# Last expert pair and kernel tail: split weight loads, residual summed in PSUM, final norm by halves

A Trainium2 kernel in raw Bass, reviewed for correctness before it was run.

## The reference

~~~python
import jax, jax.numpy as jnp
from jax import lax
import numpy as np
D_MODEL = 1024
BATCH = 1
SEQ = 512
DEPTH = 1
D_POOL = D_MODEL // 2
POOL_WINDOWS = (2, 4, 8, 16)
POOL_GROUP = D_POOL // len(POOL_WINDOWS)
D_GLA_V = D_MODEL // 2
GLA_HEADS = 4
GLA_DK = (D_GLA_V // 2) // GLA_HEADS
GLA_DV = D_GLA_V // GLA_HEADS
GLA_RANK = 16
GATE_NORM = 16.0
GLA_CHUNK = 64
D_IN = D_POOL + 2 * GLA_HEADS * GLA_DK + 2 * D_GLA_V + 2 * GLA_RANK
N_EXPERTS = 32
N_GROUPS = 4
EXPERTS_PER_GROUP = N_EXPERTS // N_GROUPS
TOP_K = 2
D_FF = 512
MOE_BLOCK = 512
EPS = 1e-6
kernel_name = "hybrid_pool_gla_groupmoe_adaln_encoder"
def rms_norm(x):
    xf = x.astype(jnp.float32)
    y = xf * lax.rsqrt(jnp.mean(xf * xf, axis=-1, keepdims=True) + EPS)
    return y.astype(x.dtype)
def pool_mixer(u, w_pool, pool_scale):
    bn, sn, _ = u.shape
    uf = u.astype(jnp.float32)
    pos = jnp.arange(sn)
    outs = []
    for gi, w in enumerate(POOL_WINDOWS):
        ug = uf[..., gi * POOL_GROUP:(gi + 1) * POOL_GROUP]
        csum = jnp.concatenate([jnp.zeros((bn, 1, POOL_GROUP), jnp.float32), jnp.cumsum(ug, axis=1)], axis=1)
        lo = jnp.clip(pos - w // 2, 0, sn - 1)
        hi = jnp.clip(pos - w // 2 + w - 1, 0, sn - 1)
        cnt = (hi - lo + 1).astype(jnp.float32)[None, :, None]
        outs.append((csum[:, hi + 1] - csum[:, lo]) / cnt - ug)
    pooled = jnp.stack(outs, axis=2).astype(u.dtype)
    y = jnp.einsum('bsgc,gcd->bsgd', pooled, w_pool)
    return y.reshape(bn, sn, D_POOL) * pool_scale
def gla_chunked(q, k, v, loga, strict):
    bn, hn, sn, dk = q.shape
    dv = v.shape[-1]
    nc = sn // GLA_CHUNK
    q = q.reshape(bn, hn, nc, GLA_CHUNK, dk)
    k = k.reshape(bn, hn, nc, GLA_CHUNK, dk)
    v = v.reshape(bn, hn, nc, GLA_CHUNK, dv)
    b = jnp.cumsum(loga.reshape(bn, hn, nc, GLA_CHUNK, dk), axis=3)
    qe = q * jnp.exp(b)
    ke = k * jnp.exp(-b)
    mask = jnp.tril(jnp.ones((GLA_CHUNK, GLA_CHUNK), bool), -1 if strict else 0)
    att = jnp.where(mask, jnp.einsum('bhnid,bhnjd->bhnij', qe, ke), 0.0)
    o = jnp.einsum('bhnij,bhnjv->bhniv', att, v)
    b_last = b[..., -1:, :]
    upd = jnp.einsum('bhncd,bhncv->bhndv', k * jnp.exp(b_last - b), v)
    decay = jnp.exp(b_last[..., 0, :])
    def step(state, inp):
        u_n, g_n = inp
        return g_n[..., None] * state + u_n, state
    _, s_before = lax.scan(step, jnp.zeros((bn, hn, dk, dv), jnp.float32),
                           (jnp.moveaxis(upd, 2, 0), jnp.moveaxis(decay, 2, 0)))
    s_before = jnp.moveaxis(s_before, 0, 2)
    o = o + jnp.einsum('bhncd,bhndv->bhncv', qe, s_before)
    return o.reshape(bn, hn, sn, dv)
def gla_mixer(q, k, v, g, r_f, r_b, w_gk_up, b_gk, norm_g):
    bn, sn, _ = q.shape
    def heads(t, d):
        return t.reshape(bn, sn, GLA_HEADS, d).transpose(0, 2, 1, 3).astype(jnp.float32)
    qh = heads(q, GLA_DK) * (GLA_DK ** -0.5)
    kh = heads(k, GLA_DK)
    vh = heads(v, GLA_DV)
    la_f = heads(jax.nn.log_sigmoid((r_f @ w_gk_up[0] + b_gk[0]).astype(jnp.float32)) / GATE_NORM, GLA_DK)
    la_b = heads(jax.nn.log_sigmoid((r_b @ w_gk_up[1] + b_gk[1]).astype(jnp.float32)) / GATE_NORM, GLA_DK)
    flip = lambda t: jnp.flip(t, axis=2)
    o = gla_chunked(qh, kh, vh, la_f, False) + flip(gla_chunked(flip(qh), flip(kh), flip(vh), flip(la_b), True))
    o = o * lax.rsqrt(jnp.mean(o * o, axis=-1, keepdims=True) + EPS) * norm_g.astype(jnp.float32)
    o = o.transpose(0, 2, 1, 3).reshape(bn, sn, D_GLA_V).astype(q.dtype)
    return o * jax.nn.silu(g)
def moe_ffn(h, w_router, b_router, w1, w3, w2):
    bn, sn, d = h.shape
    t = bn * sn
    ht = h.reshape(t, d)
    s = jax.nn.sigmoid(jnp.dot(ht.astype(jnp.float32), w_router.astype(jnp.float32)))
    sel = (s + b_router.astype(jnp.float32)).reshape(t, N_GROUPS, EXPERTS_PER_GROUP)
    g_idx = jnp.argmax(lax.top_k(sel, TOP_K)[0].sum(-1), axis=-1)
    in_grp = jnp.take_along_axis(sel, g_idx[:, None, None], axis=1)[:, 0]
    _, loc = lax.top_k(in_grp, TOP_K)
    e_idx = (g_idx[:, None] * EXPERTS_PER_GROUP + loc).astype(jnp.int32)
    gw = jnp.take_along_axis(s, e_idx, axis=1)
    gw = gw / jnp.sum(gw, axis=-1, keepdims=True)
    n_assign = t * TOP_K
    flat_e = e_idx.reshape(n_assign)
    flat_w = gw.reshape(n_assign).astype(h.dtype)
    flat_tok = jnp.arange(n_assign, dtype=jnp.int32) // TOP_K
    order = jnp.argsort(flat_e)
    sorted_e = flat_e[order]
    counts = jnp.bincount(flat_e, length=N_EXPERTS).astype(jnp.int32)
    padded = (counts + MOE_BLOCK - 1) // MOE_BLOCK * MOE_BLOCK
    pad_end = jnp.cumsum(padded)
    pad_start = pad_end - padded
    start = jnp.cumsum(counts) - counts
    dest = pad_start[sorted_e] + jnp.arange(n_assign, dtype=jnp.int32) - start[sorted_e]
    n_blocks = -(-n_assign // MOE_BLOCK) + N_EXPERTS
    rows = n_blocks * MOE_BLOCK
    row_tok = jnp.full((rows,), t, jnp.int32).at[dest].set(flat_tok[order])
    row_w = jnp.zeros((rows,), h.dtype).at[dest].set(flat_w[order])
    blk_e = jnp.minimum(jnp.searchsorted(pad_end, jnp.arange(n_blocks, dtype=jnp.int32) * MOE_BLOCK, side='right'),
                        N_EXPERTS - 1)
    x_pad = jnp.concatenate([ht, jnp.zeros((1, d), h.dtype)], axis=0)
    def block_ffn(args):
        e, tok, wt = args
        xb = x_pad[tok]
        hid = jax.nn.silu(xb @ w1[e]) * (xb @ w3[e])
        return (hid @ w2[e]) * wt[:, None]
    ys = lax.map(block_ffn, (blk_e, row_tok.reshape(n_blocks, MOE_BLOCK), row_w.reshape(n_blocks, MOE_BLOCK)))
    out = jnp.zeros((t + 1, d), h.dtype).at[row_tok].add(ys.reshape(rows, d))
    return out[:t].reshape(bn, sn, d)
def setup_inputs(seed: int = 0) -> dict:
    key = jax.random.key(seed)
    ks = jax.random.split(key, 20)
    f32 = jnp.float32
    nrm = lambda k, shape, scale: jax.random.normal(k, shape, f32) * scale
    L, D = DEPTH, D_MODEL
    return {
        "x": nrm(ks[0], (BATCH, SEQ, D), 1.0),
        "c": nrm(ks[1], (BATCH, D), 1.0),
        "w_mod": nrm(ks[2], (L, D, 6 * D), 0.5 * D ** -0.5),
        "b_mod": nrm(ks[3], (L, 6 * D), 0.02),
        "w_in": nrm(ks[4], (L, D, D_IN), D ** -0.5),
        "w_pool": nrm(ks[5], (L, len(POOL_WINDOWS), POOL_GROUP, POOL_GROUP), POOL_GROUP ** -0.5),
        "pool_scale": 1.0 + nrm(ks[6], (L, D_POOL), 0.02),
        "w_gk_up": nrm(ks[7], (L, 2, GLA_RANK, GLA_HEADS * GLA_DK), GLA_RANK ** -0.5),
        "b_gk": nrm(ks[8], (L, 2, GLA_HEADS * GLA_DK), 0.1),
        "gla_norm_g": 1.0 + nrm(ks[9], (L, GLA_DV), 0.02),
        "w_out": nrm(ks[10], (L, D, D), D ** -0.5),
        "w_router": nrm(ks[11], (D, N_EXPERTS), D ** -0.5),
        "b_router": nrm(ks[12], (N_EXPERTS,), 0.01),
        "w1": nrm(ks[13], (L, N_EXPERTS, D, D_FF), D ** -0.5),
        "w3": nrm(ks[14], (L, N_EXPERTS, D, D_FF), D ** -0.5),
        "w2": nrm(ks[15], (L, N_EXPERTS, D_FF, D), D_FF ** -0.5),
        "final_g": 1.0 + nrm(ks[16], (D,), 0.02),
    }
def reference(x, c, w_mod, b_mod, w_in, w_pool, pool_scale, w_gk_up, b_gk, gla_norm_g, w_out,
              w_router, b_router, w1, w3, w2, final_g):
    split_at = np.cumsum([D_POOL, GLA_HEADS * GLA_DK, GLA_HEADS * GLA_DK, D_GLA_V, D_GLA_V, GLA_RANK]).tolist()
    c_act = jax.nn.silu(c)
    for l in range(DEPTH):
        mod = (c_act @ w_mod[l] + b_mod[l])[:, None, :]
        sh1, sc1, g1, sh2, sc2, g2 = jnp.split(mod, 6, axis=-1)
        h = rms_norm(x) * (1.0 + sc1) + sh1
        z = h @ w_in[l]
        u_pool, q, k, v, g, r_f, r_b = jnp.split(z, split_at, axis=-1)
        y_pool = pool_mixer(u_pool, w_pool[l], pool_scale[l])
        y_gla = gla_mixer(q, k, v, g, r_f, r_b, w_gk_up[l], b_gk[l], gla_norm_g[l])
        mix = jnp.concatenate([y_pool, y_gla], axis=-1) @ w_out[l]
        x = x + g1 * mix
        h = rms_norm(x) * (1.0 + sc2) + sh2
        x = x + g2 * moe_ffn(h, w_router, b_router, w1[l], w3[l], w2[l])
    return rms_norm(x) * final_g
_drawn_inputs = setup_inputs
def setup_inputs(seed=0):
    import zlib
    import numpy as np
    out = dict(_drawn_inputs(seed))
    spreads = {}
    factors = {'pool_scale': 5.452, 'b_gk': 4.255, 'gla_norm_g': 4.331, 'final_g': 2.869}
    for name, (base, spread) in spreads.items():
        noise = np.random.default_rng([zlib.crc32(name.encode()), seed]).standard_normal(out[name].shape)
        drawn = base * np.exp(spread * noise) if base else spread * noise
        out[name] = __import__('jax').numpy.asarray(drawn.astype(out[name].dtype))
    for name, factor in factors.items():
        out[name] = (out[name] * factor).astype(out[name].dtype)
    return out
~~~

## The kernel before

This version passed the check below.

Parts that the change does not touch are left out, as marked.

~~~python
from contextlib import ExitStack
import numpy as np
import concourse.bass as bass
from concourse import mybir
F32 = mybir.dt.float32
F32R = mybir.dt.float32r
BF16 = mybir.dt.bfloat16
I32 = mybir.dt.int32
ALU = mybir.AluOpType
ACT = mybir.ActivationFunctionType
AX_X = mybir.AxisListType.X
P = 128
D = 1024
S = 512
KD = D // P
NT = S // P
DG = 512
WINDOWS = (2, 4, 8, 16)
HEADS, DK, DV = 4, 64, 128
RANK = 16
CHUNK = 64
NCH = S // CHUNK
GATE_NORM = 16.0
E_N, G_N, EPG = 32, 4, 8
DFF = 512
KF = DFF // P
EPS = 1e-6
CAP = 64
PAIRS = E_N // 2
ROUNDS = S // CAP
UNIT = 4096
SLOTS = 8
PRE_SLOTS = 4
UPP = 6
XPAIR = 3
XUNITS = 3
XTRA = S * 2 // CAP
HALVES_FIRST = (0, 2, 4, 6, 1, 3, 5, 7)
AHEAD = 2
BUFS = 4
SC = dict(c=(0, 8), bmod=(8, 24), pscale=(24, 28), bgk=(28, 32), ng=(32, 33), eps=(33, 34))
SC_N = 34
CP = dict(ident=(0, 128), iota=(128, 192), off=(192, 200), tok=(200, 204), quarter=(204, 205))
CP_N = 205
CT = dict(reset=(0, 512), ones=(512, 640), sel=(640, 768), lower=(768, 896), fold=(896, 928))
CT_N = 928
CM_N = 256
CE_N = 2 * 26
def pool_offsets():
    out, at, ed = [], 0, 0
    for w in WINDOWS:
        out.append((at, w // 2, ed))
        at += S + w - 1
        ed += w - 1
    return out, at, ed
POOL_AT, POOL_N, EDGE_N = pool_offsets()
# ... lines 57 to 83 left out
JOBS = ([f"xT{k}" for k in range(4)] + ["mr0", "xT4", "xT5", "mr2", "xT6", "xT7", "mcol0", "mr1", "mr3", "mcol1"]
# ... lines 85 to 95 left out
JOB = {n: i for i, n in enumerate(JOBS)}
assert len(JOB) == len(JOBS)
STREAM = dict(m0=0, m2=1, u=2, m1=3, m3=0, qk=1, v=3, g=0, m4=2, m5=1, m6=3, m7=0, m8=2, m9=1, m10=3, m11=0, wo0=2, wo1=1)
NAMES = list(STREAM)
def arrival(name):
    return [n for n in NAMES if STREAM[n] == STREAM[name]].index(name) + 1
SPLIT = ["u", "qk", "v", "g", "wo0", "wo1"]
DEPTH = 4
LAST_JOB = ["u3", "k1", "v3", "g3", "wo03", "wo13"]
OUT_SCALAR = (["mr0", "mr2", "mr1", "mr3"]
# ... lines 106 to 111 left out
OUT_VECTOR = ([f"xT{k}" for k in range(KD)] + ["mcol0", "mcol1"] + [f"v{i}" for i in range(4)] + [f"mb{i}" for i in range(4, 8)]
# ... lines 113 to 117 left out
PRE_USES = [list(STREAM.values()).count(i) for i in range(SLOTS)]
def build(nc, A, out, g2_row, x1_row):
    ctx = ExitStack()
    with ctx:
        def sb(name, shape, dt=F32):
            return ctx.enter_context(nc.sbuf_tensor(name, shape, dt))
        def sem(name):
            return ctx.enter_context(nc.semaphore(name))
# ... lines 126 to 135 left out
        YA = SLOTS * UNIT + 4 * UNIT
# ... lines 137 to 189 left out
        rankm = take(NT * (E_N + 2)).rearrange("p (t e) -> p t e", t=NT)
        gwt = take(NT * (E_N + 2)).rearrange("p (t e) -> p t e", t=NT)
        pair_cols = take(NT * 4).rearrange("p (t e c) -> p t e c", t=NT, e=2)
        w_slot = take(BUFS)
        row_of = take(BUFS).bitcast(I32)
        extra_e = take(XTRA).bitcast(I32)
        extra_r = take(XTRA).bitcast(I32)
        extra_n = take(2).bitcast(I32)
        modc = take(16)
        cs = take(KD)
        ssq = take(NT)
        table_in = take(1)
        rstd = take(NT)
        b_rt = take(E_N)
        rank_pair = take(NT * 2).rearrange("p (t e) -> p t e", t=NT)
        decay = take(4 * NCH).rearrange("p (a c) -> p a c", a=4)
        scr = ring[:, 6:SLOTS, :].rearrange("p a n -> p (a n)")
        q_s = scr[:, 0:1024].rearrange("p (a t) -> p a t", a=2)
        k_s = scr[:, 1024:2048].rearrange("p (a t) -> p a t", a=2)
        v_s = scr[:, 2048:4096].rearrange("p (t c) -> p t c", t=NT)
        g_s = scr[:, 4096:6144].rearrange("p (h t) -> p h t", h=HEADS)
        up = scr[:, 4096:4096 + POOL_N]
        modr = scr[:, 4096:6144]
        base = 4096 + POOL_N
        ct = scr[:, base:base + CT_N + EDGE_N]
        reset, ones, sel, lower, fold = (ct[:, a:b] for a, b in CT.values())
        edge = ct[:, CT_N:CT_N + EDGE_N]
        base += CT_N + EDGE_N
        ta, tb = spread[:, 2 * D:2 * D + 528], scr[:, base:base + 528]
        rst = tb[:, 0:512]
        base += 528
# ... lines 221 to 258 left out
        bank = [ctx.enter_context(nc.psum_tensor(f"bank{i}", [P, 512], F32)) for i in range(8)]
        def sems(names):
            return [sem(n) for n in names.split()]
        landed = [sem(f"landed{i}") for i in range(SLOTS)]
# ... lines 263 to 270 left out
        pads_zero, pooled, neg_abs, gate_exp, softplus, b_ready = sems("pads_zero pooled neg_abs gate_exp softplus b_ready")
        exp_ready, qe_ready, kd_ready, att_zero = sems("exp_ready qe_ready kd_ready att_zero")
        ss_done, ss_root, rst_ready, cat_ready, mix_scaled, h2_scaled, h2_ready, lgt_done, lgt_out, chosen = sems(
            "ss_done ss_root rst_ready cat_ready mix_scaled h2_scaled h2_ready lgt_done lgt_out chosen")
        g2_saved, g2_in, rows_zero, moe_init = sems("g2_saved g2_in rows_zero moe_init")
        rank_cols, p_ready, gath, turned, xg_ready, pt_psum, pt_ready, w_ready = sems(
            "rank_cols onehot_ready gathered turned xg_ready pt_psum pt_ready w_ready")
        a_done, sil_ready, hid_ready, t_done, hidt_ready = sems(
            "up_done sil_ready hid_ready hid_transposed hidt_ready")
        y_done, yf_ready, yh_ready, yl_ready, c_done, acc_done = sems(
            "down_done yf_ready yh_ready yl_ready combined acc_done")
        listed, x_weights, x_cols, x_hot, x_gath, x_rows, x_turn, x_xg, x_up, x_sil, x_hid = sems(
            "extra_listed extra_weights extra_cols extra_hot extra_gathered extra_rows_ready extra_turned extra_xg extra_up extra_silu extra_hid")
        x_t, x_ht, x_down, x_yf, x_yh, x_yl, x_c, x_end, lists_chain = sems(
            "extra_transposed extra_hidt extra_down extra_yf extra_yh extra_yl extra_combined extra_end lists_chain")
        fin_table, tail_in, fin_ssq, fin_std, fin_rec, fin, stored = sems(
            "fin_table tail_in fin_ssq fin_std fin_rec fin stored")
        block = ctx.enter_context(nc.Block())
        w_mod, w_in, w_out = A["w_mod"][0], A["w_in"][0], A["w_out"][0]
        def rows(w):
            return w.rearrange("(k p) n -> p k n", p=P)
        def unit(slot, k):
            return ring[:, slot, :].rearrange("p (k n) -> p k n", k=k)
        def pre_source(name):
            if name[0] == "m":
                i = int(name[1:])
                return rows(w_mod)[:, :, i * 512:(i + 1) * 512]
            if name[:2] == "wo":
                i = int(name[2:])
                return rows(w_out)[:, :, i * 512:(i + 1) * 512]
            i = dict(u=0, qk=1, v=2, g=3)[name]
            return rows(w_in)[:, :, i * 512:(i + 1) * 512]
        UNITS, XUNIT = [], []
        for p_ in range(PAIRS):
            UNITS += [(p_, k_) for k_ in range(UPP)]
            if p_ == XPAIR:
                XUNIT = list(range(len(UNITS), len(UNITS) + XUNITS))
                UNITS += [(None, k_) for k_ in range(XUNITS)]
        FIRST = [UNITS.index((p_, 0)) for p_ in range(PAIRS)]
# ... lines 310 to 321 left out
        def read_out(eng, name):
            if name in OUT_SCALAR:
                eng.wait_ge(out_scalar, OUT_SCALAR.index(name) + 1)
            else:
                eng.wait_ge(out_vector, OUT_VECTOR.index(name) + 1)
        def further_rounds(eng, extra_round):
            blocks = eng.value_load(extra_n[0:1, 0:1], min_val=0, max_val=XTRA)
# ... lines 329 to 344 left out
        def _(sp):
            x_r = A["x"][0].rearrange("(t p) n -> p t n", p=P)
            sp.dma_start(cols, A["cols"]).then_inc(cols_in, 16)
            for t in range(NT):
                sp.dma_start(x1[:, t, :], x_r[:, t, :]).then_inc(x_in[t], 16)
            for name, slot in STREAM.items():
                if arrival(name) > 1:
                    used_up(sp, [n for n in NAMES if STREAM[n] == slot][arrival(name) - 2])
                sp.dma_start(unit(slot, KD), pre_source(name)).then_inc(landed[slot], 16)
            def expert_unit(n):
                slot = n % SLOTS
                pair, k = UNITS[n]
                e = 2 * pair + k % 2
                w, kk = ((w1_r, KD), (w3_r, KD), (w2_r, KF))[k // 2]
                sp.dma_start(unit(slot, kk), w[:, e, :, :]).then_inc(landed[slot], 16)
            sp.wait_ge(g2_saved, 16)
            for n in (3, 0, 2, 1, 4, 5, 6, 7):
                if n < PRE_SLOTS:
                    used_up(sp, [m for m in NAMES if STREAM[m] == n][-1])
                elif n == PRE_SLOTS:
                    sp.wait_ge(job_done, JOB["wo13"] + 1)
                    sp.dma_start(g2b[:, :], g2_row.to_broadcast([P, D])).then_inc(g2_in, 16)
                expert_unit(n)
            sp.wait_ge(moe_init, 1)
            sp.wait_ge(listed, 1)
            blocks_ahead = sp.value_load(extra_n[0:1, 1:2], min_val=AHEAD, max_val=XTRA + AHEAD)
            def slot_used_up(n):
                p, k = UNITS[n]
                if p is None:
                    sp.wait_ge(x_down if k == 2 else x_up, blocks_ahead)
                elif k < 4:
                    sp.wait_ge(a_done, 2 * p + (1 + k // 2))
                else:
                    sp.wait_ge(y_done, 2 * p + 2)
            def extra_units(j):
                e = sp.value_load(extra_e[0:1, bass.ds(j, 1)], min_val=0, max_val=E_N - 1)
                if not isinstance(j, int):
                    sp.wait_ge(x_down, j + AHEAD)
                for n, w, kk in zip(XUNIT, (w1_r, w3_r, w2_r), (KD, KD, KF)):
                    src = w[:, bass.ds(e, 1), :, :].rearrange("p e k n -> p (e k) n")
                    sp.dma_start(unit(n % SLOTS, kk), src).then_inc(x_weights, 16)
            for n in range(SLOTS, len(UNITS)):
                slot_used_up(n - SLOTS)
                if n not in XUNIT:
                    expert_unit(n)
                elif n == XUNIT[-1]:
                    further_rounds(sp, extra_units)
            sp.wait_ge(y_done, 2 * (PAIRS - 1))
            sp.dma_start(tail_fg, A["final_g"].rearrange("(a n) -> a n", a=1).to_broadcast([P, D])).then_inc(tail_in, 16)
            out_r = out[0].rearrange("(t p) n -> p t n", p=P)
            for t in range(NT):
                sp.wait_ge(fin, t + 1)
                sp.dma_start(out_r[:, t, :], acc[:, t, :]).then_inc(stored, 16)
            sp.wait_ge(stored, 16 * NT)
        def h2_tile(eng, t):
            eng.wait_ge(h2_ready, t + 1)
        def partial_bank(t):
            return bank[JOB[f"hT{t // 2}{t % 2}"] % 8]
        @block.tensor
        def _(pe):
            mm = nc.tensor.matmul
            todo = iter(JOBS)
            def start(name):
# ... lines 408 to 587 left out
            def norms_spread():
                pe.wait_ge(rst_ready, 1)
                for h in range(HEADS):
                    b = norm_banks[h]
                    r_ = slice(32 * h, 32 * h + 32)
                    mm(b[:, :], sel[r_, :], rst[r_, :], start=True, stop=True, tile_position=(32 * h, 0)).then_inc(job_done, 1)
            def cat_parts(k):
                pe.wait_ge(cat_hi_ready, k + 1)
# ... lines 596 to 654 left out
            pe.wait_ge(chosen, 1)
            for t in range(NT):
                for u in range(t + 1):
                    last = mm(b[:, t * E_N:(t + 1) * E_N], lower_b if u == t else ones_b, chosen_b[:, u, :],
                              start=u == 0, stop=u == t)
            last.then_inc(job_done, 1)
            b = start("cnt")
            for u in range(NT):
                last = mm(b[:, 0:E_N], ones_b, chosen_b[:, u, :], start=u == 0, stop=u == NT - 1)
            last.then_inc(job_done, 1)
            pe.wait_ge(out_vector, len(OUT_VECTOR))
            pe.wait_ge(out_scalar, len(OUT_SCALAR))
            A1, A3, TB, Y0, Y1, G0, G1, CA = bank
            SUM_BANKS = (TB, CA, Y0, Y1)
            EXTRA_BANKS = (TB, CA, A1, A3, G0, G1, Y1, Y0)
            def turn_rows():
                by_k = xg_rows[:, :].rearrange("s (p k) -> s k p", k=KD)
                for k in range(KD):
                    g = (G0, G1)[k // 4]
                    last = nc.tensor.transpose(g[:, (k % 4) * P:(k % 4 + 1) * P], by_k[:, k, :], ident)
                    if k % 4 == 3:
                        last.then_inc(turned, 1)
            def turn_hid():
                by_k = hid.rearrange("s (p k) -> s k p", k=KF)
                for k in range(KF):
                    last = nc.tensor.transpose(TB[:, k * P:(k + 1) * P], by_k[:, k, :], ident)
                return last
            def slots_to_partitions():
                for e in range(2):
                    for t in range(NT):
                        mm(A1[e * CAP:(e + 1) * CAP, 0:2], onehot[:, t, e * CAP:(e + 1) * CAP],
                           pair_cols[:, t, e, :], start=t == 0, stop=t == NT - 1)
                for t in range(NT):
                    last = nc.tensor.transpose(CA[:, t * P:(t + 1) * P], onehot[:, t, :], ident)
                return last
            def up_product(n0, xb, w):
                bk = (A1, A3)[w]
                for k in range(KD):
                    for e in range(2):
                        n = n0 + 2 * w + e
                        last = mm(bk[e * CAP:(e + 1) * CAP, :], xb[:, k, e * CAP:(e + 1) * CAP],
                                  unit(n % SLOTS, KD)[:, k, :], start=k == 0, stop=k == KD - 1)
                return last
            def down_half(n0, hf):
                bk = (Y0, Y1)[hf]
                for k in range(KF):
                    for e in range(2):
                        n = n0 + 4 + e
                        last = mm(bk[e * CAP:(e + 1) * CAP, :], hid_t[:, k, e * CAP:(e + 1) * CAP],
                                  unit(n % SLOTS, KF)[:, k, hf * 512:(hf + 1) * 512],
                                  start=k == 0, stop=k == KF - 1)
                return last
            def combine_group(g, buf, hi, lo, bk):
                t, hf = g // 2, g % 2
                c = slice(hf * 512, (hf + 1) * 512)
# ... lines 710 to 718 left out
            def extra_turn():
# ... lines 720 to 722 left out
                return last
            def extra_up_product(xb):
                for j in range(4):
                    for kh in range(2):
# ... lines 727 to 749 left out
            pe.wait_ge(p_ready, 2)
            pe.wait_ge(pt_ready, 1)
            pe.wait_ge(w_ready, 1)
            slots_to_partitions().then_inc(pt_psum, 1)
            turn(0)
            def pair(p):
# ... lines 756 to 759 left out
                def weights(k):
                    for e in range(2):
                        n = n0 + 2 * k + e
                        pe.wait_ge(landed[n % SLOTS], landed_at(n))
                def combine(groups):
                    for g in groups:
                        if g >= 4:
                            pe.wait_ge(acc_done, 8 * p - 8 + (g - 3))
                        combine_group(g, (p - 1) % BUFS, y_hi, y_lo, SUM_BANKS[g % 4]).then_inc(c_done, 1)
                pe.wait_ge(xg_ready, 2 * p + 2)
                pe.wait_ge(w_ready, p + 1 + min(to_come, 1))
                if before:
                    pe.wait_ge(sil_ready, p)
                weights(0)
                up_product(n0, xg[:, p % 2], 0).then_inc(a_done, 1)
                if before:
                    pe.wait_ge(yl_ready, 2 * p)
                    pe.wait_ge(pt_ready, p + 1 + min(to_come, 1))
                    pe.wait_ge(hidt_ready, p)
                    combine(range(4))
                    pe.wait_ge(hid_ready, p)
                weights(1)
                up_product(n0, xg[:, p % 2], 1).then_inc(a_done, 1)
                if before:
                    combine(range(4, 8))
                    pe.wait_ge(acc_done, 8 * p - 8 + 5)
                pe.wait_ge(hid_ready, p + 1)
                turn_hid().then_inc(t_done, 1)
                if nxt > 1:
                    pe.wait_ge(p_ready, p + 3)
                    if before:
                        pe.wait_ge(acc_done, 8 * p - 8 + 6)
                    else:
                        pe.wait_ge(pt_ready, 2)
                    pe.wait_ge(sil_ready, p + 1)
                    slots_to_partitions().then_inc(pt_psum, 1)
                if nxt > 0:
                    turn(p + 1)
                weights(2)
                if before:
                    pe.wait_ge(acc_done, 8 * p)
                pe.wait_ge(hidt_ready, p + 1)
                for hf in range(2):
                    down_half(n0, hf).then_inc(y_done, 1)
            def extra_round(j):
                p = XPAIR
                xb, buf = xg[:, p % 2], (p + 3) % BUFS
                pe.wait_ge(xg_ready, 2 * p + 4)
                pe.wait_ge(pt_ready, p + 3)
                pe.wait_ge(w_ready, p + 3)
                pe.wait_ge(x_hot, j + 1)
                extra_gather()
                slots_to_partitions().then_inc(x_gath, 1)
                pe.wait_ge(x_rows, j + 1)
                extra_turn().then_inc(x_turn, 1)
                pe.wait_ge(x_xg, j + 1)
                pe.wait_ge(x_weights, 48 * j + 48)
                extra_up_product(xb).then_inc(x_up, 1)
                pe.wait_ge(x_hid, j + 1)
                turn_hid().then_inc(x_t, 1)
                pe.wait_ge(x_ht, j + 1)
                pe.wait_ge(yl_ready, 2 * p + 2)
                extra_down_product().then_inc(x_down, 1)
                pe.wait_ge(x_yl, j + 1)
                for i, g in enumerate(HALVES_FIRST):
                    extra_combine_group(g, buf, EXTRA_BANKS[i]).then_inc(x_c, 1)
                pe.wait_ge(x_end, j + 1)
            pe.wait_ge(listed, 1)
            for p in range(PAIRS):
                pair(p)
                if p == XPAIR:
                    further_rounds(pe, extra_round)
            pe.wait_ge(pt_ready, PAIRS)
            pe.wait_ge(sil_ready, PAIRS)
            for i, g in enumerate(HALVES_FIRST):
                if i % 4 == 0:
                    pe.wait_ge(yl_ready, 2 * PAIRS - 1 + i // 4)
                combine_group(g, (PAIRS - 1) % BUFS, y_hi, y_lo, EXTRA_BANKS[i]).then_inc(c_done, 1)
        def part_free(eng, c):
            if c >= DEPTH:
                u, k = divmod(c - DEPTH, KD)
                if k < KD - 1:
                    eng.wait_ge(chunk_used, (KD - 1) * u + k + 1)
                else:
                    eng.wait_ge(job_done, JOB[LAST_JOB[u]] + 1)
        def wo_part_free(eng, c):
            hf, k = divmod(c - 4 * KD, KD)
            if hf == 0:
                eng.wait_ge(job_done, JOB["g3"] + 1)
            elif k < KD - 1:
                eng.wait_ge(chunk_used, (KD - 1) * 4 + k + 1)
            else:
                eng.wait_ge(job_done, JOB["wo03"] + 1)
# ... lines 853 to 856 left out
        def _(act):
            a = nc.scalar.activation
            act.dma_start(cp, A["const_keep"]).then_inc(ident_in, 16)
            act.wait_ge(cols_in, 16)
            a(cs, col["c"], ACT.Silu).then_inc(cs_ready, 1)
            for t in range(NT):
                act.wait_ge(x_in[t], 16)
                a(xn[:, t, :], x1[:, t, :], ACT.Square, accum_out=ssq[:, t:t + 1]).then_inc(ssq_ready, 1)
                act.wait_ge(ssq_ready, t + 1)
                a(rstd[:, t:t + 1], ssq[:, t:t + 1], ACT.Sqrt, bias=col["eps"], scale=1.0 / D).then_inc(std_ready, 1)
            def mod_copy(i):
                b = full(act, f"mr{i}")
# ... lines 869 to 880 left out
            def mixed(k):
                read_out(act, f"xT{k}")
                a(h_raw[:, k, :], h_raw[:, k, :], ACT.Identity, bias=modc[:, k:k + 1],
                  scale=modc[:, 8 + k:9 + k]).then_inc(h_mixed, 1)
            mod_copy(0)
            mod_copy(2)
# ... lines 887 to 917 left out
            for i, name in enumerate(("q0", "q1", "k0", "k1")):
                b = full(act, name)
                dst = (q_s, q_s, k_s, k_s)[i][:, i % 2, :]
                a(dst, b[:, :], ACT.Copy, scale=DK ** -0.5 if i < 2 else 1.0).then_inc(out_scalar, 1)
            for i in range(4):
                b = full(act, f"gk{i}")
                a(la[:, i // 2, i % 2, :], b[:, :], ACT.Identity, bias=col["bgk"][:, i:i + 1]).then_inc(out_scalar, 1)
            high_parts(20, 22)
            for i in range(4):
# ... lines 927 to 982 left out
            def row_norm(t):
                read_out(act, f"wo1{t}")
                if t == 2:
                    a(h2t[:, :, 3 * P:4 * P], x1[:, t, :].rearrange("p (k n) -> p k n", k=KD), ACT.Square,
                      accum_out=ssq[:, t:t + 1]).then_inc(ssq_ready, 1)
                else:
                    a(h2[:, t, :], x1[:, t, :], ACT.Square, accum_out=ssq[:, t:t + 1]).then_inc(ssq_ready, 1)
                act.wait_ge(ssq_ready, NT + t + 1)
                a(rstd[:, t:t + 1], ssq[:, t:t + 1], ACT.Sqrt, bias=col["eps"], scale=1.0 / D).then_inc(std_ready, 1)
            def partial_sums(t):
                act.wait_ge(lgt_done, t + 1)
                c = slice(t * P, (t + 1) * P)
                nc.scalar.copy(logits_t[:, c], partial_bank(t)[:, 0:P]).then_inc(lgt_out, 1)
            def rows_turned(t):
                h2_tile(act, t)
                act.dma_start(x1_row[t * P:(t + 1) * P, :], h2[:, t, :]).then_inc(h2_saved, 16)
                for hf in range(2):
                    b = full(act, f"hT{t}{hf}")
# ... lines 1001 to 1020 left out
            def take_slots(q, buf):
                act.wait_ge(pt_psum, q + 1)
                nc.scalar.copy(slot_tok[:, buf, :], CA[:, :]).then_inc(pt_ready, 1)
            def turned_rows(q, buf):
                for hf in range(2):
                    act.wait_ge(turned, 2 * q + hf + 1)
                    take_turned(buf, hf).then_inc(xg_ready, 1)
            act.wait_ge(moe_init, 1)
            for q in range(2):
                take_slots(q, q)
            turned_rows(0, 0)
            def pair(p):
                to_come = PAIRS - 1 - p
                act.wait_ge(a_done, 2 * p + 1)
                if p > 0:
                    act.wait_ge(hid_ready, p)
                a(sil, A1[:, :], ACT.Silu).then_inc(sil_ready, 1)
                act.wait_ge(t_done, p + 1)
                nc.scalar.copy(hid_t.rearrange("p k s -> p (k s)"), TB[:, :]).then_inc(hidt_ready, 1)
                if to_come > 1:
                    take_slots(p + 2, (p + 2) % BUFS)
                if to_come > 0:
                    turned_rows(p + 1, (p + 1) % 2)
                for hf in range(2):
                    c = slice(hf * 512, (hf + 1) * 512)
                    act.wait_ge(yf_ready, 2 * p + 1 + hf)
                    nc.scalar.copy(y_hi[:, c], y_raw[:, c]).then_inc(yh_ready, 1)
            def extra_round(j):
                p = XPAIR
                buf = (p + 3) % BUFS
                act.wait_ge(x_gath, j + 1)
                nc.scalar.copy(extra_rows[:, :], G0[:, :]).then_inc(x_rows, 1)
                nc.scalar.copy(slot_tok[:, buf, :], CA[:, :])
                nc.scalar.copy(w_slot[:, buf:buf + 1], A1[:, 0:1])
                act.wait_ge(x_turn, j + 1)
                nc.scalar.copy(xg[:, p % 2, 0:4, :].rearrange("p k s -> p (k s)"), G1[:, :]).then_inc(x_xg, 1)
                act.wait_ge(x_up, j + (AHEAD + 1))
                a(sil[0:CAP, :], A1[CAP:2 * CAP, :], ACT.Silu).then_inc(x_sil, 1)
                act.wait_ge(x_t, j + 1)
                nc.scalar.copy(hid_t.rearrange("p k s -> p (k s)"), TB[:, :]).then_inc(x_ht, 1)
                act.wait_ge(x_yf, j + 1)
                nc.scalar.copy(extra_y_hi[:, :], extra_y_raw[:, :]).then_inc(x_yh, 1)
            act.wait_ge(listed, 1)
            for p in range(PAIRS):
                pair(p)
                if p == XPAIR:
                    further_rounds(act, extra_round)
            a(rstd[:, 0:1], col["eps"], ACT.Sqrt).then_inc(fin_table, 1)
            act.wait_ge(fin_table, 1)
            for t in range(NT):
                act.wait_ge(acc_done, 8 * (PAIRS - 1) + HALVES_FIRST.index(2 * t + 1) + 1)
                a(h2[:, t, :], acc[:, t, :], ACT.Square, accum_out=ssq[:, t:t + 1]).then_inc(fin_ssq, 1)
                act.wait_ge(fin_ssq, t + 1)
                a(rstd[:, t:t + 1], ssq[:, t:t + 1], ACT.Sqrt, bias=col["eps"], scale=1.0 / D).then_inc(fin_std, 1)
        @block.vector
        def _(dve):
            v = nc.vector
            n_chain = [0]
            def link(ins):
                n_chain[0] += 1
                ins.then_inc(vector_chain, 1)
                dve.wait_ge(vector_chain, n_chain[0])
            dve.wait_ge(cs_ready, 1)
            v.tensor_copy(cb, cs.unsqueeze(2).to_broadcast([P, KD, 32])).then_inc(cb_ready, 1)
            for t in range(NT):
                dve.wait_ge(std_ready, t + 1)
                link(v.reciprocal(rstd[:, t:t + 1], rstd[:, t:t + 1]))
                v.tensor_scalar(xn[:, t, :], x1[:, t, :], rstd[:, t:t + 1], None, ALU.mult).then_inc(xn_ready, 1)
            for k in range(KD):
                b = full(dve, f"xT{k}")
                v.tensor_copy(h_raw[:, k, :], b[:, :]).then_inc(out_vector, 1)
            def mod_cols(half):
                b = full(dve, f"mcol{half}")
                sh, sc = slice(4 * half, 4 * half + 4), slice(8 + 4 * half, 12 + 4 * half)
                v.tensor_tensor(modc[:, sh], b[:, sh], col["bmod"][:, sh], ALU.add)
                v.scalar_tensor_tensor(modc[:, sc], b[:, sc], 1.0, col["bmod"][:, sc], ALU.add, ALU.add).then_inc(out_vector, 1)
            def low_weights(c0, c1):
                for c in range(c0, c1):
# ... lines 1099 to 1131 left out
            for i in range(4):
# ... lines 1133 to 1137 left out
                else:
                    ins = v.tensor_tensor_scan(t[:, ::-1], reset, y[:, ::-1], 0.0, ALU.mult, ALU.add)
                ins.then_inc(b_ready, 1)
            low_weights(24, 28)
            for t in range(NT):
# ... lines 1143 to 1300 left out
            SUM_BANKS = (TB, CA, Y0, Y1)
            EXTRA_BANKS = (TB, CA, A1, A3, G0, G1, Y1, Y0)
# ... lines 1303 to 1313 left out
            def slot_columns(q, buf):
                dve.wait_ge(pt_psum, q + 1)
                v.tensor_copy(w_slot[:, buf:buf + 1], A1[:, 0:1])
                v.tensor_scalar(row_of[:, buf:buf + 1], A1[:, 1:2], float(S), None, ALU.add).then_inc(w_ready, 1)
            def weighted(raw, buf, hf):
                c = slice(hf * 512, (hf + 1) * 512)
                return v.scalar_tensor_tensor(raw[:, c], (Y0, Y1)[hf][:, :], w_slot[:, buf:buf + 1], g2b[:, c], ALU.mult, ALU.mult)
            def low_part(lo, raw, hi, hf):
                c = slice(hf * 512, (hf + 1) * 512)
                return v.tensor_tensor(lo[:, c], raw[:, c], hi[:, c].bitcast(F32), ALU.subtract)
            def add_group(g, bk):
                t, hf = g // 2, g % 2
                c = slice(hf * 512, (hf + 1) * 512)
                return v.tensor_tensor(acc[:, t, c], acc[:, t, c], bk[:, :], ALU.add)
            def add_up(p, groups):
                for g in groups:
                    dve.wait_ge(c_done, 8 * p - 8 + (g + 1))
                    add_group(g, SUM_BANKS[g % 4]).then_inc(acc_done, 1)
            dve.wait_ge(job_done, len(JOBS))
            dve.wait_ge(out_scalar, len(OUT_SCALAR))
            one_hot_pair(0)
            slot_columns(0, 0)
            one_hot_pair(1)
            slot_columns(1, 1)
            n_lists = [0]
            def then(ins):
                n_lists[0] += 1
                ins.then_inc(lists_chain, 1)
                dve.wait_ge(lists_chain, n_lists[0])
            rounds_off = offs[:, 1:ROUNDS].unsqueeze(1).to_broadcast([P, E_N, ROUNDS - 1])
# ... lines 1344 to 1360 left out
            def pair(p):
# ... lines 1362 to 1365 left out
                if p > 0:
                    add_up(p, range(4))
                dve.wait_ge(a_done, 2 * p + 2)
                dve.wait_ge(sil_ready, p + 1)
                v.tensor_tensor(hid, sil, A3[:, :], ALU.mult).then_inc(hid_ready, 1)
                if p > 0:
                    add_up(p, range(4, 8))
                if to_come > 1:
                    slot_columns(p + 2, (p + 2) % BUFS)
                for hf in range(2):
                    dve.wait_ge(y_done, 2 * p + 1 + hf)
                    weighted(y_raw, p % BUFS, hf).then_inc(yf_ready, 1)
                    dve.wait_ge(yh_ready, 2 * p + 1 + hf)
                    low_part(y_lo, y_raw, y_hi, hf).then_inc(yl_ready, 1)
            def extra_round(j):
                p = XPAIR
# ... lines 1382 to 1386 left out
                dve.wait_ge(x_sil, j + 1)
                v.tensor_tensor(hid[0:CAP, :], sil[0:CAP, :], A1[0:CAP, :], ALU.mult).then_inc(x_hid, 1)
                dve.wait_ge(x_down, j + (AHEAD + 1))
                for hf in range(2):
                    r_ = slice(hf * CAP, (hf + 1) * CAP)
                    ins = v.scalar_tensor_tensor(extra_y_raw[r_, :], Y0[r_, :], w_slot[r_, buf:buf + 1],
                                                 g2b[r_, hf * 512:(hf + 1) * 512], ALU.mult, ALU.mult)
                ins.then_inc(x_yf, 1)
                dve.wait_ge(x_yh, j + 1)
                v.tensor_tensor(extra_y_lo[:, :], extra_y_raw[:, :], extra_y_hi[:, :].bitcast(F32),
                                ALU.subtract).then_inc(x_yl, 1)
                for i, g in enumerate(HALVES_FIRST):
                    dve.wait_ge(x_c, j * 8 + (i + 1))
                    ins = add_group(g, EXTRA_BANKS[i])
                ins.then_inc(x_end, 1)
            for p in range(PAIRS):
                pair(p)
                if p == XPAIR:
                    further_rounds(dve, extra_round)
            for i, g in enumerate(HALVES_FIRST):
                dve.wait_ge(c_done, 8 * (PAIRS - 1) + i + 1)
                add_group(g, EXTRA_BANKS[i]).then_inc(acc_done, 1)
            dve.wait_ge(tail_in, 16)
            for t in range(NT):
                dve.wait_ge(fin_std, t + 1)
                v.reciprocal(rstd[:, t:t + 1], rstd[:, t:t + 1]).then_inc(fin_rec, 1)
                dve.wait_ge(fin_rec, t + 1)
                v.scalar_tensor_tensor(acc[:, t, :], acc[:, t, :], rstd[:, t:t + 1], tail_fg,
                                       ALU.mult, ALU.mult).then_inc(fin, 1)
        @block.gpsimd
        def _(pool):
            g_ = nc.gpsimd
            n_chain = [0]
            def link(ins):
                n_chain[0] += 1
                ins.then_inc(pool_chain, 1)
                pool.wait_ge(pool_chain, n_chain[0])
            pool.wait_ge(job_done, JOB["mcol1"] + 1)
            g_.memset(up, 0.0).then_inc(pads_zero, 1)
            pool.wait_ge(tmp_in, 16)
            for g, w in enumerate(WINDOWS):
                o, left, ed = POOL_AT[g]
                read_out(pool, f"u{g}")
                src, n, m = up[:, o:o + S + w - 1], S + w - 1, 1
# ... lines 1431 to 1441 left out
                link(g_.tensor_scalar(src[:, 0:S], src[:, 0:S], 1.0 / w, None, ALU.mult))
                g_.tensor_tensor(u, src[:, 0:S], u, ALU.subtract).then_inc(pooled, 1)
                pool.wait_ge(pooled, g + 1)
            pool.wait_ge(job_done, JOB["g3"] + 1)
# ... lines 1446 to 1455 left out
            for q in range(PAIRS):
                pool.wait_ge(w_ready, q + 1)
                if q > 0:
                    pool.wait_ge(turned, 2 * q)
                g_.indirect_dma_start(xg_rows[:, :], None, x1_row,
                                      bass.IndirectOffsetOnAxis(ap=row_of[:, q % BUFS:q % BUFS + 1], axis=0),
                                      bounds_check=S - 1, oob_is_err=False).then_inc(gath, 16)
def kernel(**inputs):
    import numpy as _np
# ... lines 1465 to 1486 left out
    A = {}
    for n in arrays:
        arrays[n] = _np.ascontiguousarray(arrays[n])
        A[n] = nc.dram_tensor(f"in_{n}", arrays[n].shape, _mybir.dt.from_np(arrays[n].dtype), kind="ExternalInput").ap()
    out = nc.dram_tensor("out_0", (1, S, D), F32, kind="ExternalOutput").ap()
    g2_row = nc.dram_tensor("g2_row", (1, D), F32, kind="Internal").ap()
    x1_row = nc.dram_tensor("x1_rows", (S, D), F32, kind="Internal").ap()
# ... lines 1494 to 1497 left out
~~~

## The change

The change shortens the end of the kernel, where nothing is left to overlap with. The last pair's weights arrive in four parts per matrix, each with its own semaphore, so the up and down products can start on the first part. The running sum is put into six PSUM banks by an identity matmul while the tensor engine would otherwise wait, so the last combine finishes there and only two groups still need a vector add. The final RMS norm squares six of the eight half rows straight from their banks and the other two from `acc`, joins the two half sums through the bias of the square root, and scales those six from PSUM into `acc`.

~~~diff
--- before.py
+++ after.py
@@ -37,8 +37,9 @@
 XTRA = S * 2 // CAP
 HALVES_FIRST = (0, 2, 4, 6, 1, 3, 5, 7)
 AHEAD = 2
 BUFS = 4
+PARTS = 4
 SC = dict(c=(0, 8), bmod=(8, 24), pscale=(24, 28), bgk=(28, 32), ng=(32, 33), eps=(33, 34))
 SC_N = 34
 CP = dict(ident=(0, 128), iota=(128, 192), off=(192, 200), tok=(200, 204), quarter=(204, 205))
 CP_N = 205
@@ -201,8 +202,9 @@
         table_in = take(1)
         rstd = take(NT)
         b_rt = take(E_N)
         rank_pair = take(NT * 2).rearrange("p (t e) -> p t e", t=NT)
+        half_ssq = rank_pair
         decay = take(4 * NCH).rearrange("p (a c) -> p a c", a=4)
         scr = ring[:, 6:SLOTS, :].rearrange("p a n -> p (a n)")
         q_s = scr[:, 0:1024].rearrange("p (a t) -> p a t", a=2)
         k_s = scr[:, 1024:2048].rearrange("p (a t) -> p a t", a=2)
@@ -282,10 +284,11 @@
         listed, x_weights, x_cols, x_hot, x_gath, x_rows, x_turn, x_xg, x_up, x_sil, x_hid = sems(
             "extra_listed extra_weights extra_cols extra_hot extra_gathered extra_rows_ready extra_turned extra_xg extra_up extra_silu extra_hid")
         x_t, x_ht, x_down, x_yf, x_yh, x_yl, x_c, x_end, lists_chain = sems(
             "extra_transposed extra_hidt extra_down extra_yf extra_yh extra_yl extra_combined extra_end lists_chain")
-        fin_table, tail_in, fin_ssq, fin_std, fin_rec, fin, stored = sems(
-            "fin_table tail_in fin_ssq fin_std fin_rec fin stored")
+        fin_table, tail_in, fin_ssq, fin_std, fin_rec, fin, stored, fin_sum, fin_added = sems(
+            "fin_table tail_in fin_ssq fin_std fin_rec fin stored fin_summed fin_added")
+        last_landed = [[sem(f"last_landed{i}_{j}") for j in range(PARTS)] for i in range(3)]
         block = ctx.enter_context(nc.Block())
         w_mod, w_in, w_out = A["w_mod"][0], A["w_in"][0], A["w_out"][0]
         def rows(w):
             return w.rearrange("(k p) n -> p k n", p=P)
@@ -382,14 +385,25 @@
                     sp.wait_ge(x_down, j + AHEAD)
                 for n, w, kk in zip(XUNIT, (w1_r, w3_r, w2_r), (KD, KD, KF)):
                     src = w[:, bass.ds(e, 1), :, :].rearrange("p e k n -> p (e k) n")
                     sp.dma_start(unit(n % SLOTS, kk), src).then_inc(x_weights, 16)
-            for n in range(SLOTS, len(UNITS)):
+            def last_units(i):
+                n0 = FIRST[PAIRS - 1] + 2 * i
+                w, kk = ((w1_r, KD), (w3_r, KD), (w2_r, KF))[i]
+                slot_used_up(n0 - SLOTS)
+                slot_used_up(n0 + 1 - SLOTS)
+                for j in range(PARTS):
+                    k = slice(j * kk // PARTS, (j + 1) * kk // PARTS)
+                    for e in range(2):
+                        sp.dma_start(unit((n0 + e) % SLOTS, kk)[:, k, :], w[:, 2 * PAIRS - 2 + e, k, :]).then_inc(last_landed[i][j], 16)
+            for n in range(SLOTS, FIRST[PAIRS - 1]):
                 slot_used_up(n - SLOTS)
                 if n not in XUNIT:
                     expert_unit(n)
                 elif n == XUNIT[-1]:
                     further_rounds(sp, extra_units)
+            for i in range(3):
+                last_units(i)
             sp.wait_ge(y_done, 2 * (PAIRS - 1))
             sp.dma_start(tail_fg, A["final_g"].rearrange("(a n) -> a n", a=1).to_broadcast([P, D])).then_inc(tail_in, 16)
             out_r = out[0].rearrange("(t p) n -> p t n", p=P)
             for t in range(NT):
@@ -666,8 +680,9 @@
             pe.wait_ge(out_scalar, len(OUT_SCALAR))
             A1, A3, TB, Y0, Y1, G0, G1, CA = bank
             SUM_BANKS = (TB, CA, Y0, Y1)
             EXTRA_BANKS = (TB, CA, A1, A3, G0, G1, Y1, Y0)
+            FINAL_BANKS = (CA, G0, G1, A1, A3, TB, Y1, Y0)
             def turn_rows():
                 by_k = xg_rows[:, :].rearrange("s (p k) -> s k p", k=KD)
                 for k in range(KD):
                     g = (G0, G1)[k // 4]
@@ -686,11 +701,11 @@
                            pair_cols[:, t, e, :], start=t == 0, stop=t == NT - 1)
                 for t in range(NT):
                     last = nc.tensor.transpose(CA[:, t * P:(t + 1) * P], onehot[:, t, :], ident)
                 return last
-            def up_product(n0, xb, w):
+            def up_product(n0, xb, w, ks=range(KD)):
                 bk = (A1, A3)[w]
-                for k in range(KD):
+                for k in ks:
                     for e in range(2):
                         n = n0 + 2 * w + e
                         last = mm(bk[e * CAP:(e + 1) * CAP, :], xb[:, k, e * CAP:(e + 1) * CAP],
                                   unit(n % SLOTS, KD)[:, k, :], start=k == 0, stop=k == KD - 1)
@@ -823,19 +838,72 @@
                 pe.wait_ge(x_yl, j + 1)
                 for i, g in enumerate(HALVES_FIRST):
                     extra_combine_group(g, buf, EXTRA_BANKS[i]).then_inc(x_c, 1)
                 pe.wait_ge(x_end, j + 1)
+            def last_pair():
+                p = PAIRS - 1
+                n0 = FIRST[p]
+                xb = xg[:, p % 2]
+                def up_part(i, j):
+                    pe.wait_ge(last_landed[i][j], 32)
+                    n = KD // PARTS
+                    return up_product(n0, xb, i, range(j * n, (j + 1) * n))
+                def combine(g):
+                    if g >= 4:
+                        pe.wait_ge(acc_done, 8 * p - 8 + (g - 3))
+                    combine_group(g, (p - 1) % BUFS, y_hi, y_lo, SUM_BANKS[g % 4]).then_inc(c_done, 1)
+                def sum_so_far(i):
+                    g = HALVES_FIRST[i]
+                    mm(FINAL_BANKS[i][:, :], ident, acc[:, g // 2, (g % 2) * 512:(g % 2 + 1) * 512], start=True, stop=False)
+                pe.wait_ge(xg_ready, 2 * p + 2)
+                pe.wait_ge(w_ready, p + 1)
+                pe.wait_ge(sil_ready, p)
+                for j in range(PARTS):
+                    last = up_part(0, j)
+                last.then_inc(a_done, 1)
+                pe.wait_ge(yl_ready, 2 * p)
+                pe.wait_ge(pt_ready, p + 1)
+                pe.wait_ge(hidt_ready, p)
+                for g in range(4):
+                    combine(g)
+                pe.wait_ge(hid_ready, p)
+                for j in range(PARTS):
+                    last = up_part(1, j)
+                    if j < PARTS - 1:
+                        for g in ((4,), (5,), (6, 7))[j]:
+                            combine(g)
+                last.then_inc(a_done, 1)
+                pe.wait_ge(acc_done, 8 * p)
+                for i in range(3):
+                    sum_so_far(i)
+                pe.wait_ge(hid_ready, p + 1)
+                turn_hid().then_inc(t_done, 1)
+                pe.wait_ge(hidt_ready, p + 1)
+                for k in range(KF):
+                    pe.wait_ge(last_landed[2][k], 32)
+                    for hf in range(2):
+                        for e in range(2):
+                            r = slice(e * CAP, (e + 1) * CAP)
+                            last = mm((Y0, Y1)[hf][r, :], hid_t[:, k, r], unit((n0 + 4 + e) % SLOTS, KF)[:, k, hf * 512:(hf + 1) * 512],
+                                      start=k == 0, stop=k == KF - 1)
+                        if k == KF - 1:
+                            last.then_inc(y_done, 1)
+                pe.wait_ge(sil_ready, p + 1)
+                for i in range(3, 6):
+                    sum_so_far(i)
+                for i, g in enumerate(HALVES_FIRST):
+                    if i % 4 == 0:
+                        pe.wait_ge(yl_ready, 2 * p + 1 + i // 4)
+                    t, c = g // 2, slice((g % 2) * 512, (g % 2 + 1) * 512)
+                    s_ = slot_tok[:, p % BUFS, t * P:(t + 1) * P]
+                    mm(FINAL_BANKS[i][:, :], s_, y_hi[:, c], start=i >= 6, stop=False)
+                    mm(FINAL_BANKS[i][:, :], s_, y_lo[:, c], start=False, stop=True).then_inc(c_done, 1)
             pe.wait_ge(listed, 1)
-            for p in range(PAIRS):
+            for p in range(PAIRS - 1):
                 pair(p)
                 if p == XPAIR:
                     further_rounds(pe, extra_round)
-            pe.wait_ge(pt_ready, PAIRS)
-            pe.wait_ge(sil_ready, PAIRS)
-            for i, g in enumerate(HALVES_FIRST):
-                if i % 4 == 0:
-                    pe.wait_ge(yl_ready, 2 * PAIRS - 1 + i // 4)
-                combine_group(g, (PAIRS - 1) % BUFS, y_hi, y_lo, EXTRA_BANKS[i]).then_inc(c_done, 1)
+            last_pair()
         def part_free(eng, c):
             if c >= DEPTH:
                 u, k = divmod(c - DEPTH, KD)
                 if k < KD - 1:
@@ -1066,13 +1134,27 @@
                 if p == XPAIR:
                     further_rounds(act, extra_round)
             a(rstd[:, 0:1], col["eps"], ACT.Sqrt).then_inc(fin_table, 1)
             act.wait_ge(fin_table, 1)
+            FINAL_BANKS = (CA, G0, G1, A1, A3, TB, Y1, Y0)
+            def square(i):
+                g = HALVES_FIRST[i]
+                t, hf = g // 2, g % 2
+                c = slice(hf * 512, (hf + 1) * 512)
+                act.wait_ge(c_done, 8 * (PAIRS - 1) + i + 1)
+                if i >= 6:
+                    act.wait_ge(fin_added, i - 5)
+                src = FINAL_BANKS[i][:, :] if i < 6 else acc[:, t, c]
+                a(h2[:, t, c], src, ACT.Square, accum_out=half_ssq[:, t, hf:hf + 1]).then_inc(fin_ssq, 1)
             for t in range(NT):
-                act.wait_ge(acc_done, 8 * (PAIRS - 1) + HALVES_FIRST.index(2 * t + 1) + 1)
-                a(h2[:, t, :], acc[:, t, :], ACT.Square, accum_out=ssq[:, t:t + 1]).then_inc(fin_ssq, 1)
-                act.wait_ge(fin_ssq, t + 1)
-                a(rstd[:, t:t + 1], ssq[:, t:t + 1], ACT.Sqrt, bias=col["eps"], scale=1.0 / D).then_inc(fin_std, 1)
+                square(t)
+            act.wait_ge(fin_ssq, NT)
+            a(half_ssq[:, :, 0], half_ssq[:, :, 0], ACT.Identity, bias=col["eps"], scale=1.0 / D).then_inc(fin_sum, 1)
+            act.wait_ge(fin_sum, 1)
+            for t in range(NT):
+                square(NT + t)
+                act.wait_ge(fin_ssq, NT + t + 1)
+                a(rstd[:, t:t + 1], half_ssq[:, t, 1:2], ACT.Sqrt, bias=half_ssq[:, t, 0:1], scale=1.0 / D).then_inc(fin_std, 1)
         @block.vector
         def _(dve):
             v = nc.vector
             n_chain = [0]
@@ -1398,22 +1480,42 @@
                 for i, g in enumerate(HALVES_FIRST):
                     dve.wait_ge(x_c, j * 8 + (i + 1))
                     ins = add_group(g, EXTRA_BANKS[i])
                 ins.then_inc(x_end, 1)
-            for p in range(PAIRS):
+            def last_pair():
+                p = PAIRS - 1
+                add_up(p, range(8))
+                dve.wait_ge(a_done, 2 * p + 2)
+                dve.wait_ge(sil_ready, p + 1)
+                v.tensor_tensor(hid, sil, A3[:, :], ALU.mult).then_inc(hid_ready, 1)
+                for hf in range(2):
+                    dve.wait_ge(y_done, 2 * p + 1 + hf)
+                    weighted(y_raw, p % BUFS, hf).then_inc(yf_ready, 1)
+                for hf in range(2):
+                    dve.wait_ge(yh_ready, 2 * p + 1 + hf)
+                    low_part(y_lo, y_raw, y_hi, hf).then_inc(yl_ready, 1)
+            for p in range(PAIRS - 1):
                 pair(p)
                 if p == XPAIR:
                     further_rounds(dve, extra_round)
-            for i, g in enumerate(HALVES_FIRST):
+            last_pair()
+            FINAL_BANKS = (CA, G0, G1, A1, A3, TB, Y1, Y0)
+            def last_add(i):
                 dve.wait_ge(c_done, 8 * (PAIRS - 1) + i + 1)
-                add_group(g, EXTRA_BANKS[i]).then_inc(acc_done, 1)
+                add_group(HALVES_FIRST[i], FINAL_BANKS[i]).then_inc(fin_added, 1)
             dve.wait_ge(tail_in, 16)
             for t in range(NT):
+                if t < 2:
+                    last_add(6 + t)
                 dve.wait_ge(fin_std, t + 1)
                 v.reciprocal(rstd[:, t:t + 1], rstd[:, t:t + 1]).then_inc(fin_rec, 1)
                 dve.wait_ge(fin_rec, t + 1)
-                v.scalar_tensor_tensor(acc[:, t, :], acc[:, t, :], rstd[:, t:t + 1], tail_fg,
-                                       ALU.mult, ALU.mult).then_inc(fin, 1)
+                for hf in range(2):
+                    i = HALVES_FIRST.index(2 * t + hf)
+                    c = slice(hf * 512, (hf + 1) * 512)
+                    src = FINAL_BANKS[i][:, :] if i < 6 else acc[:, t, c]
+                    ins = v.scalar_tensor_tensor(acc[:, t, c], src, rstd[:, t:t + 1], tail_fg[:, c], ALU.mult, ALU.mult)
+                ins.then_inc(fin, 1)
         @block.gpsimd
         def _(pool):
             g_ = nc.gpsimd
             n_chain = [0]
~~~

## The check

The check is the build for the chip, then a run in the instruction-level simulator with its race detector on. The run must end, and the outputs must be finite and agree with the reference within bounds. The ways it can end:

A. it passes
B. a data race: two accesses to the same memory (SBUF, PSUM or DRAM) that nothing orders, a PSUM bank conflict among them
C. a semaphore race: a wait that different increments can meet, or an increment or clear that is not ordered with a wait and can change what the wait sees
D. deadlock or hang: instructions wait on each other for ever, whether the build finds the cycle, the simulator stops, or the run times out
E. NaN or inf turns up in an output or on the way
F. wrong values: finite, but they differ from the reference by more than the check allows
G. a read of memory that was never written or still holds another tile's data, or an access out of bounds
H. the build refuses the kernel: no space, an operand or instruction that the hardware rules do not allow, or a check of the builder such as low-precision accumulation
I. the chip stops the program with an error

## The review, before the run

**Weight parts.** `FIRST[15]` is 15·6+3 = 93, so the normal loop loads units 8..92 and `last_units` loads 93..98 into slots 5, 6, 7, 0, 1, 2. Their guards are `slot_used_up` of 85..90, the same units as before. Each `last_landed[i][j]` receives two DMAs of 16, and the PE waits for 32, the full total. Part j covers k = 2j, 2j+1 for w1 and w3, and k = j for w2, which matches `up_part` and the down loop. The change adds 14 semaphores. The visible lists suggest a total under the 256 on the core, of which some are reserved.

**PE against DVE in the last pair.** `combine(g)` for g ≥ 4 waits `acc_done` 112+(g−3), so each sum bank has been read before reuse. DVE runs `add_up(p, range(8))` before it waits for `a_done` 32. The PE issues all eight combines before that increment and needs only adds 1..4 for them, so there is no cycle. A3 is guarded by `hid_ready` 15, and A1 by `sil_ready` 15 and `w_ready` 16.

**Banks for `sum_so_far`.**
- CA: `acc_done` 120 and `pt_ready` 16.
- G0 and G1: `xg_ready` 32.
- A1: `sil_ready` 16, waited for just before.
- A3: `hid_ready` 16.
- TB: `hidt_ready` 16.
- Y1 and Y0 (i = 6, 7): both `weighted` reads precede `yl_ready` 32, waited for at i = 4.

**Accumulation flags.** Banks 0..5 get start in `sum_so_far`, then `start=i >= 6` is false, and the `y_lo` product stops. Banks 6 and 7 start at `y_hi`, and DVE adds `acc` afterwards. Nothing is counted twice or dropped. Y0 and Y1 being open together in the down loop is safe because they are different banks; within a bank the two experts use separate quadrants.

**Y chain.** DVE now does both `weighted` calls, then both `low_part` calls. The `y_raw` halves are disjoint, and `yh_ready` 31 and 32 order each read through ACT. The first four final groups use half 0 (`yl_ready` 31), the rest half 1 (32).

**Tail counts.** `c_done` stands at 120 before the final groups, and `square(i)` waits 121+i. `fin_ssq` reaches 4 before the Identity, then 5..8. `square(6)` and `square(7)` wait `fin_added` 1 and 2. DVE does those adds before waiting for `fin_std` 1 and 2, which ACT posts before `square(6)`, so this does not deadlock. DVE reads bank t, and for t below 2 also bank 4+t, only after `fin_std` t+1, when ACT has finished with them. `acc` is overwritten after the PE's identity reads, ordered by `c_done` through ACT. The unsignalled first half of the scale is covered by FIFO order on DVE, a pattern the kernel already uses.

**Aliases.** `half_ssq = rank_pair` reuses DVE's one-hot scratch. Its last use precedes `p_ready` 16, which the PE waited for in pair 13.

The place that deserves the least trust is the write to `h2[:, t, c]`. It used to follow five or more final adds; now it starts at `c_done` 121, while `low_part` of half 1 and the PE may still use `y_raw`, `y_hi`, `y_lo` and `slot_tok`. The layout of `h2` is not shown. The old version already wrote row 0 of `h2` while the PE could still be reading `y_hi`, `y_lo` and `slot_tok`. The name and value of `YA` suggest a Y area past the four units after the ring, so an overlap looks unlikely.

**Numerics.** The bias is ss0/D + eps and the scale 1/D applies to ss1, which is the right mean square. The identity product is plain fp32, provided `ident` and `acc` are fp32, as the transposes and the output DMA imply. Mixing it with the split `y_hi`/`y_lo` products in one fp32 bank is harmless.

Chances: A 84%, B 6%, C 1%, D 2%, E 1%, F 2%, G 1%, H 3%, I 0%.

Forecast: A

## The result

The version passed the check. It also gave the right result on a Trainium2 chip.

## Which parts matter

Each of these was run through the same check:

- the change without its part at lines 832 to 1074 (from `pe.wait_ge(pt_ready, PAIRS)`) of the kernel before: deadlocked ("DeadlockException: Deadlock detected! / simulate(): machine quiescent with 13 timeline(s) still parked — deadlock: /   core 0 I-3692: parked on SemWait { wait: SyncWait { sync_type: semaphore, id: 171, ant_name: Some("sil_ready"), wait_mode: sem_ge_imm, wait_value: Some(16), wait_reg: None }, receive_overhead_ns: 12 }")

## Why

The pass rests on orderings most of which can be followed line by line. One run with a part left out bears on how the pieces fit together.

**The left-out run.** Without the part from `pe.wait_ge(pt_ready, PAIRS)` on, the tensor engine keeps `for p in range(PAIRS - 1):` but never calls `last_pair()`. It issues pairs 0 to 14, so `a_done` stops at 30 and `c_done` at 112. It then runs the old `pe.wait_ge(sil_ready, PAIRS)`, which needs 16.

The sixteenth `sil_ready` comes from ScalarE's `pair(15)`, after `act.wait_ge(a_done, 2 * p + 1)`, that is 31. No remaining instruction posts 31. VectorE's `last_pair` meanwhile waits for `c_done` 113. The tool names the `sil_ready` wait for 16; the other twelve parked timelines are not printed. The old ScalarE tail also came back in that run. It waits for `acc_done` 125, while the new VectorE tail posts `fin_added`, so it would have stopped too (not reached).

**Preloading six banks with the running sum.** `pe.wait_ge(acc_done, 8 * p)` is 120, the last add of pair 14. It completes the sum of pairs 0 to 14 in `acc` and frees the sum banks before `sum_so_far` reads `acc` and writes CA. The other banks follow their last readers: G0 and G1 after `xg_ready` 32, A1 after `sil_ready` 16, A3 after `hid_ready` 16, TB after `hidt_ready` 16. Preloading A1 with the first three, before `hid_ready` 16, could have overwritten the bank while Silu read it (not run).

**Accumulation flags.** `start=i >= 6` keeps the preloaded sums in `FINAL_BANKS[0]` to `FINAL_BANKS[5]` and starts Y1 and Y0 afresh, whose groups VectorE adds to `acc`. The Trainium skill's page on PSUM says that a starting matmul overwrites, so `start=True` for all eight would have dropped `acc` from six groups (not run).

**Split weights.** Two DMAs raise each `last_landed[i][j]` to 32, and the wait is for 32. A wait for 16 could have been met by a mixture of both transfers (not run). `slot_used_up` covers units 85 to 90, which held slots 5, 6, 7, 0, 1, 2 before.

**Tail.** ScalarE squares halves 0 to 3 at `c_done` 121 to 124, then 4 and 5, posting `fin_std` 1 and 2. Only then does it wait for `fin_added` 1 and 2. VectorE posts `fin_added` 1 before any `fin_std` wait and `fin_added` 2 after `fin_std` 1. No cycle remains. VectorE reads `FINAL_BANKS[t]`, and for t below 2 `FINAL_BANKS[4 + t]`, for scaling only after `fin_std` t+1, so ScalarE and VectorE do not read one of these banks at once in the tail.

**Numbers.** The bias holds ss0/D + eps and the root adds ss1/D, which is the full mean square. `act.wait_ge(fin_sum, 1)` orders the bias before its use.

**What stays open.** The layouts of `h2` and `tail_fg` and the body of `one_hot_pair` are in left-out lines. That `h2` and the reused `rank_pair` are safe is supported by the pass with the race detector on, not by a printed line. Whether the drawn input entered the further rounds is not shown, and neither is any gain in time.

## On a chip

This version also gave the right result on a Trainium2 chip; other inputs and repeated runs are not shown. The Trainium skill's page on PSUM says that two engines on one bank and quadrant at once raise an error and can corrupt data. By the code, `c_done` and `fin_std` keep the engines apart on each final bank in the tail, and `fin_added` orders the two last adds into `acc` before ScalarE squares them.

## The review in hindsight

The forecast of A was right. What decided it was giving each entry of `FINAL_BANKS` its last reader and the wait that covers it, then counting `c_done` from 120 and `fin_added` against `fin_std` through the tail.

One step was weaker than the rest. The write to `h2[:, t, c]` now starts at `c_done` 121, while `low_part` of half 1 may still be running, and the review closed this only by the old version's similar write and by the name and value of `YA`. The layout is in left-out lines, so no printed line could settle it, and the review did mark it as the least trusted place. The claim about the last use of `rank_pair` likewise rests on a body that is not printed.

The review did not say that the loop bound `range(PAIRS - 1)` and the call to `last_pair()` must change together on the tensor engine, nor that ScalarE's tail must stop waiting for `acc_done`. The left-out run shows the first. Neither omission misled the forecast.

## What to carry to other kernels

When the last trip of a loop is moved into a function of its own, recount every semaphore on every engine: a shortened loop without the matching call leaves later waits with no producer, as the left-out run showed. When idle PSUM banks are given a new role, list each bank's last reader and the wait that covers it before the first new write. Check that in each accumulation group only the first matmul on a bank and quadrant carries the start flag, and that no other group still open there is hit by it, since the Trainium skill's page on PSUM says that it overwrites its output and clears the written bits of the whole bank on the quadrants it touches.
